# A change to a kernel

A Trainium2 kernel in raw Bass. Each change is traced through the code before it is run; then its result is given, and at the end why.

## The inputs

From the reference program:

~~~python
D_MODEL = 2048
BATCH = 1
SEQ = 512
DEPTH = 1
N_META = 16
MIX_WIDTH = D_MODEL
RWKV_WIDTH = MIX_WIDTH // 2
RWKV_HEAD_DIM = 64
RWKV_HEADS = RWKV_WIDTH // RWKV_HEAD_DIM
RWKV_LORA_W = 64
RWKV_LORA_A = 64
RWKV_SHIFT_COLS = 3 * RWKV_WIDTH + RWKV_LORA_W + RWKV_LORA_A
RWKV_COLS = RWKV_SHIFT_COLS + RWKV_WIDTH
DIFF_WIDTH = MIX_WIDTH - RWKV_WIDTH
DIFF_HEAD_DIM = 64
DIFF_V_DIM = 2 * DIFF_HEAD_DIM
DIFF_HEADS = DIFF_WIDTH // DIFF_V_DIM
DIFF_COLS = 4 * DIFF_WIDTH
IN_COLS = RWKV_COLS + DIFF_COLS
ROPE_THETA = 10000.0
Q_BLOCK = 128
NORM_EPS = 1e-6
GN_EPS = 64e-5
SUBLN_EPS = 1e-5
kernel_name = "hymba_rwkv7_diffattn_hybrid"
_drawn_inputs = setup_inputs
def setup_inputs(seed: int = 0) -> dict:
    key = jax.random.key(seed)
    ks = jax.random.split(key, 24)
    f32 = jnp.float32
    nrm = lambda k, shape, s: jax.random.normal(k, shape, f32) * s
    H, Dh = RWKV_HEADS, RWKV_HEAD_DIM
    return {
        "x": nrm(ks[0], (BATCH, SEQ, D_MODEL), 1.0),
        "meta_tokens": nrm(ks[1], (N_META, D_MODEL), 1.0),
        "pre_norm_w": 1.0 + nrm(ks[2], (DEPTH, D_MODEL), 0.05),
        "w_in": nrm(ks[3], (DEPTH, D_MODEL, IN_COLS), D_MODEL ** -0.5),
        "rwkv_mu": jax.random.uniform(ks[4], (DEPTH, RWKV_SHIFT_COLS), f32, 0.0, 1.0),
        "rwkv_w0": jax.random.uniform(ks[5], (DEPTH, RWKV_WIDTH), f32, -3.0, 1.0),
        "rwkv_w_up": nrm(ks[6], (DEPTH, RWKV_LORA_W, RWKV_WIDTH), 0.1),
        "rwkv_a0": nrm(ks[7], (DEPTH, RWKV_WIDTH), 0.1),
        "rwkv_a_up": nrm(ks[8], (DEPTH, RWKV_LORA_A, RWKV_WIDTH), 0.1),
        "rwkv_k_k": 0.85 + nrm(ks[9], (DEPTH, RWKV_WIDTH), 0.05),
        "rwkv_k_a": 1.0 + nrm(ks[10], (DEPTH, RWKV_WIDTH), 0.05),
        "rwkv_r_k": nrm(ks[11], (DEPTH, H, Dh), 0.1),
        "rwkv_gn_w": 1.0 + nrm(ks[12], (DEPTH, RWKV_WIDTH), 0.05),
        "rwkv_gn_b": nrm(ks[13], (DEPTH, RWKV_WIDTH), 0.01),
        "diff_lam_q1": nrm(ks[14], (DEPTH, DIFF_HEAD_DIM), 0.1),
        "diff_lam_k1": nrm(ks[15], (DEPTH, DIFF_HEAD_DIM), 0.1),
        "diff_lam_q2": nrm(ks[16], (DEPTH, DIFF_HEAD_DIM), 0.1),
        "diff_lam_k2": nrm(ks[17], (DEPTH, DIFF_HEAD_DIM), 0.1),
        "diff_subln_w": 1.0 + nrm(ks[18], (DEPTH, DIFF_V_DIM), 0.05),
        "w_out": nrm(ks[19], (DEPTH, MIX_WIDTH, D_MODEL), MIX_WIDTH ** -0.5),
        "post_norm_w": 1.0 + nrm(ks[20], (DEPTH, D_MODEL), 0.05),
    }
def setup_inputs(seed=0):
    import zlib
    import numpy as np
    out = dict(_drawn_inputs(seed))
    spreads = {}
    factors = {'rwkv_k_k': 200.0,
     'rwkv_gn_b': 35.274,
     'diff_lam_q1': 200.0,
     'diff_subln_w': 9.322,
     'rwkv_a0': 4.271,
     'rwkv_k_a': 3.654,
     'rwkv_gn_w': 3.952,
     'diff_lam_q2': 3.097}
    for name, (base, spread) in spreads.items():
        noise = np.random.default_rng([zlib.crc32(name.encode()), seed]).standard_normal(out[name].shape)
        drawn = base * np.exp(spread * noise) if base else spread * noise
        out[name] = __import__('jax').numpy.asarray(drawn.astype(out[name].dtype))
    for name, factor in factors.items():
        out[name] = (out[name] * factor).astype(out[name].dtype)
    return out
~~~

## The kernel

This version passes the check below. Parts that the changes do not touch are left out, as marked.

~~~python
import math
import numpy as np
import concourse.bass as bass
from concourse import mybir
from contextlib import ExitStack
F32 = mybir.dt.float32
F32R = mybir.dt.float32r
F16 = mybir.dt.float16
ALU = mybir.AluOpType
ACT = mybir.ActivationFunctionType
AX = mybir.AxisListType.X
P = 128
D = 2048
SEQ = 512
META = 16
L = SEQ + META
KT = D // P
RW = 1024
NP_ = RW // P
HD = 64
CH = 64
PAD = CH - META
TP = PAD + L
NC = TP // CH
TG = 5
TPX = TG * P
GC = 3
NG = NC // GC
UK = 4
UPT = KT // UK
RING = 4
AHEAD = 3
LORA_COL = 3 * RW
G_COL = LORA_COL + P
ATT_COL = G_COL + RW
TILE_COLS = {"rwkv": (RW, 2 * RW, 0, G_COL),
             "attn": (ATT_COL, ATT_COL + RW, ATT_COL + 2 * RW, ATT_COL + 3 * RW)}
FULL = {"rwkv": (True, True, True, False), "attn": (False, True, True, False)}
N_TILES = 1 + 4 * 2 * NP_
EDGE = 248
TURN = 512 - META - 3 * P
EPS, GN_EPS, SUB_EPS = 1e-6, 64e-5, 1e-5
LAM0 = 0.8 - 0.6 * math.exp(0.0)
C_DECAY = math.exp(-0.5)
NEG = -3.0e38
PC = {}
# ... lines 47 to 51 left out
N_PAR = _n
NORM_ORDER = (4, 0, 1, 2, 3)
# ... lines 54 to 79 left out
LEVELS = 6
# ... lines 81 to 87 left out
def hybrid_layer(nc, x, meta_tokens, pre_norm_w, w_in, rwkv_mu, rwkv_w0, rwkv_w_up, rwkv_a0, rwkv_a_up,
# ... lines 89 to 91 left out
    with ctx:
        def sb(name, shape, dt=F32):
            return ctx.enter_context(nc.sbuf_tensor(name, shape, dt))
        def sem(name):
            return ctx.enter_context(nc.semaphore(name))
        hn_hi = sb("hn_hi", [P, KT, L], F32R)
        hn_lo = sb("hn_lo", [P, KT, L], F32R)
        w_raw = sb("w_raw", [P, RING, UK * P])
        w_hi = sb("w_hi", [P, RING, UK * P], F32R)
        w_lo = sb("w_lo", [P, RING, UK * P], F32R)
# ... lines 102 to 114 left out
        xk = sb("xk", [P, TP])
        xv = sb("xv", [P, TP])
# ... lines 117 to 121 left out
        ARENA = 16184
        arena = sb("arena", [P, ARENA])
        taken = {}
        def carve(stage, name, n, dt=F32):
            at = taken.get(stage, 0)
            words = n if dt is F32 else n // 2
            taken[stage] = at + words
            assert taken[stage] <= ARENA, (stage, name, taken[stage])
            v = arena[:, at:at + words]
            return v if dt is F32 else v.bitcast(dt)
# ... lines 132 to 149 left out
        def two(name, n, dt=F32):
            return [carve("rwkv", f"{name}{b}", n, dt) for b in range(2)]
# ... lines 152 to 174 left out
        def beside(*pair):
            three = [v.rearrange("p (c t) -> p c t", c=GC) for v in pair]
            return three, [v[:, :, 0:P] for v in three], [v[:, :, P:] for v in three]
# ... lines 178 to 183 left out
        lam_in = carve("start", "lam_in", 4 * HD)
        lam_p = carve("start", "lam_p", HD)
        lam_s = carve("start", "lam_s", 4)
        norm_s = carve("start", "norm_s", 16)
        junk = carve("start", "junk", D)
        junk_d = carve("start", "junk_d", D)
        taken["attn"] = 2 * SEQ + 16
        cos_t = carve("attn", "cos_t", L)
        sin_t = carve("attn", "sin_t", L)
        q_rot = carve("attn", "q_rot", SEQ)
        kr = carve("attn", "kr", L)
        vt = carve("attn", "vt", TG * P)
        rt1 = carve("attn", "rt1", L)
        q_swap = carve("attn", "q_swap", SEQ)
        k_swap = carve("attn", "k_swap", L)
        prob = [carve("attn", f"prob{m}", L) for m in range(2)]
        attn_t = carve("attn", "attn_t", TG * P)
        o_sb = carve("attn", "o_sb", SEQ)
        o_sq = carve("attn", "o_sq", P)
        at_max = carve("attn", "at_max", 2)
        at_neg = carve("attn", "at_neg", 2)
        at_sum = carve("attn", "at_sum", 2)
        at_inv = carve("attn", "at_inv", 2)
        at_var = carve("attn", "at_var", 4)
        at_pow = carve("attn", "at_pow", 4)
        post_b = carve("end", "post_b", D)
        x_again = [carve("end", f"x_again{b}", D) for b in range(4)]
        sq_junk = carve("end", "sq_junk", SEQ)
        sq_sum = carve("end", "sq_sum", 16)
        sq_tot = carve("end", "sq_tot", 8)
        xin = big[:].rearrange("p (t d) -> p t d", t=4)
        ymix = big[:].rearrange("p (k t) -> p k t", k=KT)
        proj_out = xin
        def c32v(name):
            at, w = C32[name]
            return c32[:, at:at + w]
        def c16v(k):
            return c16[:, k * P:(k + 1) * P]
        ident, ident16 = c32v("ident"), c16v(0)
        inside = c16[:, (1 + LEVELS) * P:]
        level_masks = c16[:, P:(1 + LEVELS) * P].rearrange("p (l t) -> p l t", l=LEVELS)
        tiles = [ctx.enter_context(nc.psum_tensor(f"tile{b}", [P, 1024], F32)) for b in range(2)]
        ma = ctx.enter_context(nc.psum_tensor("ma", [P, 1024], F32))
        mb = ctx.enter_context(nc.psum_tensor("mb", [P, 1024], F32))
        S = {}
        def s(name):
            if name not in S:
                S[name] = sem(name)
            return S[name]
        arrived = [sem(f"arrived{b}") for b in range(RING)]
        block = ctx.enter_context(nc.Block())
        INV_AT, INV_SPAN, INV_STEPS = 12.5, 16.8, 15.19
        CHAIN_LAG, CHAIN_SPAN, CHAIN_STEPS = 0.18, 16, 11
        LATE_AT, LATE_SPAN = 4.97, 7.71
        GN_AT = 10.68
        BONUS_AT = 24
        GATE_AT = 24
        STAGE_DVE = (3.8, 5.03, 6, 6.7, 8.0, 8.58)
        LORA_LAG = 4
        LORA_AT = 0.8
        SQ_AT = 60
        LEVEL_1, LEVEL_2 = 1.6, 3.92
        LAST_COLS = (slice(0, SEQ), slice(SEQ, D))
        def inv_at(g, step):
            return INV_AT + INV_SPAN * g + INV_SPAN * step / INV_STEPS
        def chain_at(g, step, late, work="rwkv"):
            if late:
                return (LATE_AT if work == "rwkv" else 0.5) + LATE_SPAN * step / CHAIN_STEPS
            return INV_AT + INV_SPAN * (g + 1) + CHAIN_LAG + CHAIN_SPAN * step / CHAIN_STEPS
        def groups_so_far(i, g, late=0):
            return i * NG + (g + 1 - NG * (1 + late))
        def chunks_so_far(i, ch, late=0):
            return i * NC + (ch + 1 - NC * (1 + late))
        def rwkv_work(i, work, gn, stage, group_norm, inverse, chain):
            gens = []
            if gn:
                gens += [chain(i, NG - 1, 1, work, gn), group_norm(i, work)]
            if work == "rwkv":
                gens.append(stage(i, gn))
                for g in range(NG):
                    if g < NG - 1:
                        gens.append(chain(i, g, 0, work, gn))
                    gens.append(inverse(i, g))
            return gens
        def gn_at(work):
            return GN_AT if work == "rwkv" else 8.5
        def attn_stage_at(gn):
            return 12 if gn else 0
        def attn_at(gn, qi):
            return 20.5 + 12.2 * qi if gn else 6.5 + 13.0 * qi
        def mixed(i):
            return ymix[:, i, :]
        def column(table, at, i):
            return table[:, at + i:at + i + 1]
        def out_banks(n):
            a, b = (tiles[0], tiles[1]) if n % 2 == 0 else (ma, mb)
            return [a[:, 0:512], a[:, 512:1024], b[:, 0:512], b[:, 512:1024]]
        def squares(act, n):
            for t in range(4):
                if t < 3:
                    act.wait_ge(s("rows_done"), 3 * n + t + 1)
                else:
                    act.wait_ge(s("unit_used"), UPT * N_TILES + KT * (n + 1))
                if n + t:
                    act.wait_ge(s("out_sq"), 4 * n + t)
                nc.scalar.activation(sq_junk, out_banks(n)[t], ACT.Square,
                                     accum_out=sq_sum[:, 4 * t + n:4 * t + n + 1]).then_inc(s("out_sq"), 1)
        def upto(gens, place):
            while True:
                due = [g for g in gens if g[1] is not None and g[1] <= place]
                if not due:
                    return
                g = min(due, key=lambda g: g[1])
                g[1] = next(g[0], None)
        def begin(*gens):
            return [[g, next(g, None)] for g in gens]
        def unit_of(i, k):
            return i * 16 + (UPT + k)
        class Steps:
            def __init__(self, eng, name):
                self.eng, self.sm, self.n = eng, s(name), 0
            def __call__(self, ins):
                self.n += 1
                ins.then_inc(self.sm, 1)
                self.eng.wait_ge(self.sm, self.n)
            def quiet(self, ins):
                self.n += 1
                ins.then_inc(self.sm, 1)
            def clear(self):
                if self.n:
                    self.eng.wait_ge(self.sm, self.n)
                    self.eng.sem_clear(self.sm)
                self.n = 0
        ITER = ([("rwkv", None, False), ("rwkv", "rwkv", False)] + [("rwkv", "rwkv", True)] * (NP_ - 2)
                + [("attn", "rwkv", True), ("attn", "attn", True)] + [("attn", "attn", False)] * (NP_ - 2)
                + [(None, "attn", False)])
        def iterations(body):
            for i, (proj, work, gn) in enumerate(ITER):
                body(i, proj, work, gn)
        @block.sync
        def _(sp):
            xs = x[0].rearrange("(t p) d -> p t d", p=P)
            sp.dma_start(xm[0:META, :], meta_tokens).then_inc(s("meta_in"), 16)
            for t in range(4):
                sp.dma_start(xin[:, t, :], xs[:, t, :]).then_inc(s(f"x_in{t}"), 16)
            sp.dma_start(c32[:], c32_dram).then_inc(s("const_in"), 16)
            sp.dma_start(par_rows[0:25, :], rwkv_mu[0].rearrange("(r c) -> r c", c=P)).then_inc(s("par_in"), 16)
            for name, src in (("w0", rwkv_w0[0]), ("a0", rwkv_a0[0]), ("k_k", rwkv_k_k[0]), ("k_a", rwkv_k_a[0]),
                              ("gn_w", rwkv_gn_w[0]), ("gn_b", rwkv_gn_b[0]),
# ... lines 333 to 335 left out
                sp.dma_start(par_rows[PC[name]:PC[name] + rows, :],
                             src.rearrange("(r c) -> r c", c=P)).then_inc(s("par_in"), 16)
            def load_unit(slot, col, rows0):
                src = w_in[0, rows0:rows0 + UK * P, col].rearrange("(k p) c -> p k c", p=P)
                sp.dma_start(w_raw[:, slot, :].rearrange("p (k c) -> p k c", k=UK),
                             src).then_inc(arrived[slot], 16)
            for h in range(UPT):
                load_unit(h, slice(LORA_COL, LORA_COL + P), h * UK * P)
            sp.dma_start(c16[:], c16_dram).then_inc(s("const16_in"), 16)
            for n, v in enumerate((lam_q1, lam_k1, lam_q2, lam_k2)):
                sp.dma_start(lam_in[:, n * HD:(n + 1) * HD],
                             v[0:1, :].broadcast_to([P, HD])).then_inc(s("lam_in"), 16)
            def body(i, proj, work, gn):
                if proj is None:
                    return
                first = 0 if proj == "rwkv" else NP_
                for k in range(16):
                    if k == 9 and i == 9:
                        sp.wait_ge(s("s_taken"), NP_ * NC)
                        sp.wait_ge(s("y_done"), NP_ * NG)
                        sp.dma_start(cos_t, rope_dram[:, 0:L]).then_inc(s("rope_in"), 16)
                        sp.dma_start(sin_t, rope_dram[:, L:2 * L]).then_inc(s("rope_in"), 16)
                    lora_next = k == 7 and proj == "rwkv"
                    q, h = divmod(k, UPT)
                    at = i * P + (TILE_COLS[proj][q] - first * P)
                    col = slice(at, at + P)
                    sp.wait_ge(s("lo_done"), unit_of(i, k) - (RING - 1))
                    if lora_next and i == 0:
                        sp.wait_ge(s("zeroed"), 1)
                    elif lora_next:
                        sp.wait_ge(s("z_done"), i)
                        sp.wait_ge(s("a_done"), i)
                    load_unit(h, col, h * UK * P)
                    if lora_next:
                        c = slice(i * P, (i + 1) * P)
                        sp.dma_start(wu[0:HD, :], rwkv_w_up[0, :, c]).then_inc(s("lora_w_in"), 16)
                        sp.dma_start(au[HD:P, :], rwkv_a_up[0, :, c]).then_inc(s("lora_w_in"), 16)
            iterations(body)
            def out_units(n, features=range(KT)):
                for k in features:
                    src = w_out[0, k * P:(k + 1) * P, n * SEQ:(n + 1) * SEQ]
                    sp.wait_ge(s("lo_done"), n * KT + (UPT * N_TILES + k - (RING - 1)))
                    sp.dma_start(w_raw[:, k % RING, :], src
                                 ).then_inc(arrived[k % RING], 16)
            out_units(0)
            out_units(1, range(0, RING))
            sp.wait_ge(s("o_made"), NP_)
            sp.dma_start(post_b, post_norm_w[0:1, :].broadcast_to([P, D])).then_inc(s("post_in"), 16)
            out_units(1, range(RING, KT))
            for t in range(4):
                sp.dma_start(x_again[t], xs[:, t, :]).then_inc(s("x_back"), 16)
            for n in range(2, 4):
                out_units(n)
            outs = out[0].rearrange("(t p) d -> p t d", p=P)
            for h, cols in enumerate(LAST_COLS):
                for t in range(4):
                    if t < 3:
                        sp.wait_ge(s("out_made"), 3 * h + t + 1)
                    else:
                        sp.wait_ge(s("out_made_pool"), h + 1)
                    sp.dma_start(outs[:, t, cols], proj_out[:, t, cols]).then_inc(s("out_stored"), 16)
            sp.wait_ge(s("out_stored"), 16 * 8)
        @block.tensor
        def _(pe):
            mm = nc.tensor.matmul
            def feature_tile(o, slot, h, kk_, full, gens=(), place=0):
                kt = h * UK + kk_
                cols = slice(kk_ * P, (kk_ + 1) * P)
                parts = (((EDGE, 0, L // 2), (512, L // 2, L // 2)) if full else ((0, META, SEQ),))
                for part, (w, t) in enumerate(((w_hi, hn_hi), (w_hi, hn_lo), (w_lo, hn_hi))):
                    if part:
                        upto(gens, place - 1 + part / 3)
                    for at, tok, n in parts:
                        last = mm(o[:, at:at + n], w[:, slot, cols], t[:, kt, tok:tok + n],
                                  start=(kt == 0 and w is w_hi and t is hn_hi),
                                  stop=(kt == KT - 1 and w is w_lo))
                return last
# ... lines 413 to 418 left out
            for k in range(KT + LORA_LAG):
# ... lines 420 to 429 left out
                if k >= LORA_LAG:
                    h, c = divmod(k - LORA_LAG, UK)
                    pe.wait_ge(s("hn_lo_made"), k - LORA_LAG + 1)
                    pe.wait_ge(s("lo_done"), h + 1)
                    last = feature_tile(tiles[0], h, h, c, True)
                    if c == UK - 1:
                        last.then_inc(s("unit_used"), 1)
            pe.wait_ge(s("const16_in"), 16)
            def gn_pe(i, work):
# ... lines 439 to 443 left out
                pe.wait_ge(s("s_taken"), n * NC)
                mm(mb[:, 0:SEQ], c32v("centre"), ysum, start=True, stop=True).then_inc(s("centre_done"), 1)
                yield gn_at(work) + 4
                pe.wait_ge(s("centre_taken"), n * 2)
# ... lines 448 to 598 left out
            def attn_stage_pe(i, gn):
                n = i - NP_
                at = attn_stage_at(gn)
                yield at
                if gn:
                    pe.wait_ge(s("inv_taken"), NP_ * NG)
                else:
                    pe.wait_ge(s("o_made"), n - 1)
                pe.wait_ge(s("tile_freed"), i * 4)
                for m in range(4):
                    nc.tensor.transpose(ma[:, m * P:(m + 1) * P], xr[:, m * P:(m + 1) * P], ident)
                nc.tensor.transpose(ma[0:META, 512:512 + P], xr[:, 512:L], ident).then_inc(s("vt_turned"), 1)
# ... lines 611 to 655 left out
            def out_feature(n, k, gens=()):
                banks = out_banks(n)
                pe.wait_ge(s("lo_done"), UPT * N_TILES + n * KT + k + 1)
                if n == 0:
                    pe.wait_ge(s("y_lo"), k + 1)
                for t in range(4):
                    y = slice(t * P, (t + 1) * P)
                    mm(banks[t], hn_hi[:, k, y], w_hi[:, k % RING, :], start=(k == 0), stop=False)
                    mm(banks[t], hn_hi[:, k, y], w_lo[:, k % RING, :], start=False, stop=False)
                    last = mm(banks[t], hn_lo[:, k, y], w_hi[:, k % RING, :], start=False, stop=(k == KT - 1))
                    if t == 3:
                        last.then_inc(s("unit_used"), 1)
                    elif k == KT - 1:
                        last.then_inc(s("rows_done"), 1)
                    upto(gens, 4 * k + t)
            def body(i, proj, work, gn):
                gens = rwkv_work(i, work, gn, stage_pe, gn_pe, inv_pe, chain_pe)
                if work == "attn":
                    gens += [attn_stage_pe(i, gn), attn_pe(i, gn)]
                gens = begin(*gens)
                if proj is None:
                    upto(gens, -1)
                    pe.wait_ge(s("tile_freed"), N_TILES)
                    for k in range(KT - 1):
                        out_feature(0, k, gens)
# ... lines 681 to 683 left out
                for k in range(16):
                    q, h = divmod(k, UPT)
                    if proj is not None:
                        u = unit_of(i, k)
                        g = i * 4 + (q + 1)
                        if h == 0 and (i or q):
                            pe.wait_ge(s("tile_freed"), g - 1)
                        pe.wait_ge(s("lo_done"), u + 1)
                    for c in range(UK):
                        if proj is not None:
                            last = feature_tile(tiles[(q + 1) % 2], h, h, c, FULL[proj][q],
                                                gens if work == "rwkv" else (), k * UK + c)
                            if c == UK - 1:
                                last.then_inc(s("unit_used"), 1)
                        upto(gens, k * UK + c)
                upto(gens, 1000)
            iterations(body)
            pe.wait_ge(s("o_made"), NP_)
            for n in range(1, 4):
                if n >= 2:
                    pe.wait_ge(s("out_taken"), 4 * (n - 1))
                for k in range(KT):
                    out_feature(n, k)
        @block.scalar
        def _(act):
            A = nc.scalar.activation
            steps = Steps(act, "act_step")
            def split_hi(u, slot, turn):
                act.wait_ge(arrived[slot], turn * 16)
                if u >= RING:
                    act.wait_ge(s("unit_used"), u - (RING - 1))
                nc.scalar.copy(w_hi[:, slot, :], w_raw[:, slot, :]).then_inc(s("hi_done"), 1)
            for n, t in enumerate((4, 0, 2)):
                act.wait_ge(s(f"x_in{t}" if t < 4 else "meta_in"), 16)
                if n:
                    act.wait_ge(s("norm_sq"), n)
# ... lines 720 to 723 left out
            for k in range(KT):
                act.wait_ge(s("x_turned"), k + 1)
                o = (ma, mb)[k % 2]
                A(hn_hi[:, k, :], o[:, TURN:TURN + L], ACT.Copy,
                  scale=par[:, PC["pre"] + k:PC["pre"] + k + 1]).then_inc(s("hn_hi_made"), 1)
                if k < UPT:
                    split_hi(k, k, 1)
# ... lines 731 to 736 left out
            split_hi(UPT + AHEAD, (UPT + AHEAD) % RING, 2)
            act.wait_ge(s("unit_used"), UPT)
            act.wait_ge(s("zeroed"), 1)
            A(lora[:, PAD:TP], tiles[0][:, EDGE:EDGE + L], ACT.Copy, scale=om_mu[:, 24:25]).then_inc(s("lora_base"), 1)
            act.wait_ge(s("tile_freed"), 1)
            A(lora[0:HD, PAD:TP], lora[0:HD, PAD:TP], ACT.Tanh).then_inc(s("lora_made"), 1)
            def swap_halves(f):
                swap, src, w = ((q_swap, xk, SEQ), (k_swap, xv, L))[f]
                for rows in range(0, P, HD // 2):
                    other = rows ^ (HD // 2)
                    A(swap[rows:rows + HD // 2, 0:w], src[other:other + HD // 2, 0:w],
                      ACT.Copy).then_inc(s("swapped"), 1)
            def tile_act(i, proj, work, gn):
                if proj == "rwkv":
                    for q, (xt, mu) in enumerate(((xk, 8), (xv, 16), (xr, 0))):
# ... lines 752 to 755 left out
                        A(xt[:, PAD:TP], tiles[(q + 1) % 2][:, EDGE:EDGE + L], ACT.Copy,
                          scale=column(om_mu, mu, i)).then_inc(s("x_based"), 1)
                elif work == "attn":
                    for f in range(2):
                        yield 20.8 if gn and f == 0 else 16 * f + 16.3
                        act.wait_ge(s("tile_freed"), i * 4 + (f + 2))
                        act.wait_ge(s("roped"), (i - NP_) * 2 + (f - 1))
                        swap_halves(f)
# ... lines 764 to 766 left out
            def sq_act(i, work):
                yield SQ_AT
                act.wait_ge(s("tile_freed"), i * 4 + 2)
                if work == "rwkv":
                    act.wait_ge(s("bonus_taken"), i)
                act.wait_ge(s("zeroed"), 1)
                A(rkp[:, 0:TP], xk[:], ACT.Square, scale=column(par, PC["k_k"], i)).then_inc(s("sq_made"), 1)
            def gn_act(i, work):
                n = i - 1
                yield gn_at(work) + 2.5
                act.wait_ge(s("centre_done"), n)
                act.wait_ge(s("tile_freed"), i * 4 + 1)
                A(t512, mb[:, 0:SEQ], ACT.Copy).then_inc(s("centre_taken"), 1)
                A(t512b, mb[:, 0:SEQ], ACT.Square).then_inc(s("centre_taken"), 1)
                yield gn_at(work) + 6
                act.wait_ge(s("gn_powed"), n)
                A(t512b.rearrange("p (m d) -> p m d", d=HD), gn_pow.unsqueeze(2).broadcast_to([P, 8, HD]),
                  ACT.Copy).then_inc(s("gn_spread"), 1)
# ... lines 785 to 808 left out
                act.wait_ge(s("tile_freed"), i * 4 - 1)
# ... lines 810 to 822 left out
                act.wait_ge(s("tile_freed"), i * 4 + 1)
                A(gate2[:], gate[:], ACT.Copy).then_inc(s("gate_moved"), 1)
            def inv_act(i, g):
                b = g % 2
                n = groups_so_far(i, g)
                W = GC * P
# ... lines 829 to 861 left out
            def attn_act(i, gn):
# ... lines 863 to 867 left out
                        act.wait_ge(s("tile_freed"), i * 4 - 1)
# ... lines 869 to 877 left out
                else:
                    act.wait_ge(s("o_made"), n - 1)
                act.wait_ge(s("tile_freed"), i * 4 + 1)
                A(gate2[:], gate[:], ACT.Copy).then_inc(s("gate_moved"), 1)
                for qi in range(4):
                    base = attn_at(gn, qi)
# ... lines 884 to 894 left out
                    steps.quiet(A(attn_t[:, 0:w], ma[:, 0:w], ACT.Copy))
                    A(attn_t[0:META, 512:512 + P], ma[0:META, 512:512 + P], ACT.Copy).then_inc(s("at_taken"), 1)
                    yield base + 11.5
                    act.wait_ge(s("o_taken"), c)
                    A(o_sq, o_sb[:, qi * P:(qi + 1) * P], ACT.Square,
                      accum_out=at_var[:, qi:qi + 1]).then_inc(s("o_squared"), 1)
            def split_y_act():
                act.wait_ge(s("unit_used"), UPT * N_TILES)
                for k in range(KT):
                    yield max(4 * k - 7, -1) if k < KT - 1 else 200
                    act.wait_ge(s("y_made" if k < NP_ else "o_made"), k % NP_ + 1)
                    A(hn_hi[:, k, 0:SEQ], ymix[:, k, :], ACT.Copy).then_inc(s("y_hi"), 1)
            def body(i, proj, work, gn):
                gens = rwkv_work(i, work, gn, stage_act, gn_act, inv_act, chain_act)
                if work == "attn":
# ... lines 910 to 920 left out
                    upto(gens, k * UK + 3)
                upto(gens, 1000)
                steps.clear()
            iterations(body)
            for n in range(1, 4):
                for k in range(KT):
                    u = UPT * N_TILES + n * KT + k + AHEAD
                    if u < UPT * N_TILES + 4 * KT:
                        split_hi(u, u % RING, u // RING + 1)
                    if k == 1:
                        squares(act, n - 1)
            squares(act, 3)
            act.wait_ge(s("out_taken"), 16)
            act.wait_ge(s("tot_powed"), 1)
            for cols in LAST_COLS:
                v = proj_out[:, 3, cols]
                A(v, v, ACT.Copy, scale=sq_tot[:, 7:8]).then_inc(s("out_scaled"), 1)
        @block.gpsimd
        def _(pool):
            T = nc.gpsimd.tensor_tensor
            def split_lo(u, slot):
                pool.wait_ge(s("hi_done"), u + 1)
                T(w_lo[:, slot, :], w_raw[:, slot, :], w_hi[:, slot, :].bitcast(F32),
                  ALU.subtract).then_inc(s("lo_done"), 1)
            nc.gpsimd.memset(power[:], -0.5).then_inc(s("power_made"), 1)
            pool.wait_ge(s("power_made"), 1)
            for n, t in enumerate(NORM_ORDER):
                rows = P if t < 4 else META
                pool.wait_ge(s("norm_var"), n + 1)
                T(norm_s[0:rows, 10 + t:11 + t], norm_s[0:rows, 5 + t:6 + t], power[0:rows, 0:1],
                  ALU.pow).then_inc(s("norm_pow"), 1)
            for u in range(UPT + AHEAD):
                split_lo(u, u % RING)
            def powed(done, out_, in_, w, name, n):
                pool.wait_ge(s(done), n)
                T(out_[:, 0:w], in_[:, 0:w], power[:, 0:w], ALU.pow).then_inc(s(name), 1)
            def stage_pool(i):
                yield 2
                powed("n2_taken", kk_pow, kk_small, 2 * TG, "kk_powed", i)
            def gn_pool(i, work):
                yield gn_at(work) + 5
                powed("var_taken", gn_pow, gn_small, 8, "gn_powed", i - 1)
            def attn_pool(i, gn):
                yield attn_at(gn, 3) + 12.7
                powed("ovar_taken", at_pow, at_var, 4, "o_powed", i - NP_)
            def body(i, proj, work, gn):
                gens = []
                if work == "rwkv":
                    gens.append(stage_pool(i))
                if gn:
                    gens.append(gn_pool(i, work))
                if work == "attn":
                    gens.append(attn_pool(i, gn))
                gens = begin(*gens)
                for k in range(16):
                    split_lo(unit_of(i, k + AHEAD), (k + AHEAD) % RING)
                    upto(gens, k * UK + 3)
                upto(gens, 1000)
            iterations(body)
            for u in range(UPT * N_TILES + KT + AHEAD, UPT * N_TILES + 4 * KT):
                split_lo(u, u % RING)
            powed("tot_made", sq_tot[:, 4:8], sq_tot[:, 0:4], 4, "tot_powed", 1)
            pool.wait_ge(s("x_back"), 64)
            for h, cols in enumerate(LAST_COLS):
                pool.wait_ge(s("out_scaled"), h + 1)
                T(proj_out[:, 3, cols], proj_out[:, 3, cols], x_again[3][:, cols], ALU.add
                  ).then_inc(s("out_made_pool"), 1)
        @block.vector
        def _(dve):
            V = nc.vector
            steps = Steps(dve, "dve_step")
            TT, STT, TS = V.tensor_tensor, V.scalar_tensor_tensor, V.tensor_scalar
            def token_rows(t):
                return xin[:, t, :] if t < 4 else xm[0:META, :]
            def variance(t):
                rows = P if t < 4 else META
                TS(norm_s[0:rows, 5 + t:6 + t], norm_s[0:rows, t:t + 1], 1.0 / D, EPS, ALU.mult,
                   ALU.add).then_inc(s("norm_var"), 1)
            def squares_here(t):
                dve.wait_ge(s(f"x_in{t}"), 16)
                if t == 3:
                    dve.wait_ge(s("norm_sq_dve"), 1)
                STT(junk_d, token_rows(t), 1.0, token_rows(t), ALU.mult, ALU.mult,
                    accum_out=norm_s[:, t:t + 1]).then_inc(s("norm_sq_dve"), 1)
            def scaled(n, t):
                rows = P if t < 4 else META
                dve.wait_ge(s("norm_pow"), n + 1)
                v = token_rows(t)
                TS(v, v, norm_s[0:rows, 10 + t:11 + t], None, ALU.mult).then_inc(s("x_scaled"), 1)
            dve.wait_ge(s("norm_sq"), 1)
            variance(4)
# ... lines 1012 to 1063 left out
                lora[:, PAD + 1:TP], ALU.mult, ALU.add).then_inc(s("tile_freed"), 1)
            def tile_dve(i, proj, work, gn):
                for q in range(3):
                    yield 20 if q == 0 and gn and work == "attn" else 16 * q + 15.6
                    o = tiles[(q + 1) % 2]
                    xt = (xk, xv, xr)[q]
                    if proj == "rwkv":
                        dve.wait_ge(s("x_based"), i * 3 + (q + 1))
                        STT(xt[:, PAD + 1:TP], o[:, EDGE:EDGE + L - 1], column(par, (8, 16, 0)[q], i),
                            xt[:, PAD + 1:TP], ALU.mult, ALU.add).then_inc(s("tile_freed"), 1)
                    else:
                        dve.wait_ge(s("unit_used"), i * 16 + (8 + 4 * q))
                        if work == "rwkv":
                            dve.wait_ge(s("bonus_taken" if q == 1 else "pads_made"), NP_)
                            dve.wait_ge(s("vpad_made"), 2 * NP_)
                        else:
                            if q < 2:
                                dve.wait_ge(s("roped"), (i - NP_) * 2 + (q - 1))
                            else:
                                dve.wait_ge(s("vt_turned"), i - NP_)
                        full = FULL[proj][q]
                        n, at = (L, EDGE) if full else (SEQ, 0)
                        V.tensor_copy(xt[:, 0:n], o[:, at:at + n]).then_inc(s("tile_freed"), 1)
                yield 63.6
                dve.wait_ge(s("gate_tanh"), i + 1)
                STT(gate[:], tanh_g[:], 1.0, tiles[0][:, 0:SEQ], ALU.add, ALU.mult).then_inc(s("tile_freed"), 1)
# ... lines 1090 to 1155 left out
            def inv_dve(i, g):
                b = g % 2
                n = groups_so_far(i, g)
                W = GC * P
# ... lines 1160 to 1164 left out
                dve.wait_ge(s("ab_done"), n)
                TT(b_in[b], ma3, masks, ALU.mult).then_inc(s("ab_taken"), 1)
                dve.wait_ge(s("ab_taken"), n)
                ab32 = ab_in[b]
# ... lines 1169 to 1173 left out
                TT(g3(xt16), g3(xt16), ident16.unsqueeze(1).broadcast_to([P, GC, P]),
                   ALU.add).then_inc(s("first_made"), 1)
                yield inv_at(g, 1.5)
                dve.wait_ge(s("kb_done"), n)
                TT(k_in[b], ma3, masks, ALU.mult).then_inc(s("kb_taken"), 1)
                yield inv_at(g, LEVEL_1)
                level(1, l4[:, 0]).then_inc(s("level_1_made"), 1)
                for l in range(1, LEVELS):
                    yield inv_at(g, 1.7 + 2 * l)
                    dve.wait_ge(s("zz_done"), n * 5 + (l - 5))
                    TT(g3(z16), g3(ma[:, 512:512 + W]), ident16.unsqueeze(1).broadcast_to([P, GC, P]),
                       ALU.add).then_inc(s("zz_taken"), 1)
                    if l == 1:
                        yield inv_at(g, LEVEL_2)
                        for l2 in range(2, LEVELS):
                            level(l2, l4[:, l2 - 1])
                        TT(g3(ab_lo), ab32, g3(ab_hi), ALU.subtract).then_inc(s("levels_made"), 1)
                    yield inv_at(g, 2.7 + 2 * l)
                    dve.wait_ge(s("xt_done"), n * 5 + (l - 5))
# ... lines 1193 to 1197 left out
                dve.wait_ge(s("r_done"), n)
                TT(g3(r16), g3(ma[:, 512:512 + W]), ab32, ALU.add).then_inc(s("r_taken"), 1)
                yield inv_at(g, 14.7)
                dve.wait_ge(s("inv_done"), n)
                V.tensor_copy(t_t[b], ma[:, 0:W]).then_inc(s("inv_taken"), 1)
            def chain_dve(i, g, late, work, gn):
                for c in range(GC):
                    ch = g * GC + c
                    m = chunks_so_far(i, ch, late)
                    yield chain_at(g, 0.8 + 3 * c, late, work)
                    dve.wait_ge(s("g_done"), m)
                    V.tensor_copy(g_sb, mb[:, 0:P]).then_inc(s("g_taken"), 1)
                    yield chain_at(g, 1.8 + 3 * c, late, work)
                    dve.wait_ge(s("u_done"), m)
                    V.tensor_copy(u_sb, mb[:, 0:P]).then_inc(s("u_taken"), 1)
                    yield chain_at(g, 2.8 + 3 * c, late, work)
                    dve.wait_ge(s("s_done"), m)
                    dve.wait_ge(s("s_scaled"), m)
                    STT(state, mb[:, 0:P], w_end[:, ch:ch + 1], state0, ALU.mult, ALU.add).then_inc(s("s_taken"), 1)
            def attn_dve(i, gn):
                n = i - NP_
                at = attn_stage_at(gn)
                yield 9.3 if gn else at - 0.5
                if gn:
                    dve.wait_ge(s("s_taken"), NP_ * NC)
                    dve.wait_ge(s("y_taken"), NP_ * NG)
                    V.memset(at_max, 0.0).then_inc(s("arena_freed"), 1)
                yield 15 if gn else at - 0.3
                if gn:
                    dve.wait_ge(s("arena_freed"), 1)
                    dve.wait_ge(s("rope_in"), 32)
                if not gn:
                    dve.wait_ge(s("roped"), n * 2 - 2)
                dve.wait_ge(s("tile_freed"), i * 4 - 1)
                steps.quiet(TT(rt1[:, 0:SEQ], xk[:, 0:SEQ], cos_t[:, META:L], ALU.mult))
                dve.wait_ge(s("swapped"), n * 8 - 4)
                steps(TT(q_swap, q_swap, sin_t[:, META:L], ALU.mult))
                TT(q_rot, rt1[:, 0:SEQ], q_swap, ALU.add).then_inc(s("roped"), 1)
                yield 19.2 if gn else at + 0.2
                dve.wait_ge(s("roped"), n * 2 - 1)
                steps.quiet(TT(rt1, xv[:, 0:L], cos_t, ALU.mult))
                dve.wait_ge(s("swapped"), n * 8)
                steps(TT(k_swap, k_swap, sin_t, ALU.mult))
                TT(kr, rt1, k_swap, ALU.add).then_inc(s("roped"), 1)
                for qi in range(4):
                    base = attn_at(gn, qi)
                    c = n * 4 + (qi - 3)
                    at = EDGE if qi == 3 else 0
                    width = META + (qi + 1) * P
                    for m, o in ((0, ma), (1, mb)):
                        yield base + 1 + m
                        dve.wait_ge(s("score_done"), c * 2 + (m - 1))
                        d = o[:, at + width - P:at + width]
                        steps(TT(d, d, c32v("causal"), ALU.add))
                        steps(V.reduce_max(at_max[:, m:m + 1], o[:, at:at + width], AX))
                        TS(at_neg[:, m:m + 1], at_max[:, m:m + 1], -HD ** -0.5, None,
                           ALU.mult).then_inc(s("neg_made"), 1)
                    yield base + 5
                    dve.wait_ge(s("exp_made"), c * 2)
                    steps(V.reciprocal(at_inv, at_sum))
                    steps(TT(at_inv[:, 1:2], at_inv[:, 1:2], lam[:], ALU.mult))
                    steps(TS(prob[1][:, 0:width], prob[1][:, 0:width], at_inv[:, 1:2], None, ALU.mult))
                    STT(prob[0][:, 0:width], prob[0][:, 0:width], at_inv[:, 0:1], prob[1][:, 0:width], ALU.mult,
                        ALU.subtract).then_inc(s("combined"), 1)
                    yield base + 11
                    dve.wait_ge(s("pv_done"), c)
                    V.tensor_copy(o_sb[:, qi * P:(qi + 1) * P], mb[:, 0:P]).then_inc(s("o_taken"), 1)
                at = attn_at(gn, 3)
                yield at + 12.5
                dve.wait_ge(s("o_squared"), n * 4)
                TS(at_var, at_var, 1.0 / P, SUB_EPS, ALU.mult, ALU.add).then_inc(s("ovar_taken"), 1)
                yield at + 13
                dve.wait_ge(s("o_powed"), n)
                o3 = o_sb.rearrange("p (m d) -> p m d", m=4)
                TT(o3, o3, at_pow.unsqueeze(2).broadcast_to([P, 4, P]), ALU.mult).then_inc(s("o_scaled"), 1)
                yield at + 14.5
                dve.wait_ge(s("o_turned"), n)
                dve.wait_ge(s("gate_moved"), i)
                STT(mixed(i - 1), gate2[:], gate_sub[:], ma[:, 0:SEQ], ALU.mult, ALU.mult).then_inc(s("o_made"), 1)
            def split_y_dve():
                for k in range(KT):
                    yield max(4 * k - 7, -1) + 0.1 if k < KT - 1 else 200
                    dve.wait_ge(s("y_hi"), k + 1)
                    TT(hn_lo[:, k, 0:SEQ], ymix[:, k, :], hn_hi[:, k, 0:SEQ].bitcast(F32),
                       ALU.subtract).then_inc(s("y_lo"), 1)
            def body(i, proj, work, gn):
                gens = rwkv_work(i, work, gn, stage_dve, gn_dve, inv_dve, chain_dve)
                if work == "attn":
                    gens.append(attn_dve(i, gn))
                gens.append(tile_dve(i, proj, work, gn) if proj is not None else split_y_dve())
                upto(begin(*gens), 1000)
                steps.clear()
            steps.clear()
            iterations(body)
            dve.wait_ge(s("post_in"), 16)
            for n in range(4):
                cols = slice(n * SEQ, (n + 1) * SEQ)
                for t in range(4):
                    dve.wait_ge(s("out_sq"), 4 * n + t + 1)
                    TT(proj_out[:, t, cols], out_banks(n)[t], post_b[:, cols], ALU.mult).then_inc(s("out_taken"), 1)
            steps(V.reduce_sum(sq_tot[:, 0:4], sq_sum.rearrange("p (t n) -> p t n", n=4), AX))
            TS(sq_tot[:, 0:4], sq_tot[:, 0:4], 1.0 / D, EPS, ALU.mult, ALU.add).then_inc(s("tot_made"), 1)
            dve.wait_ge(s("tot_powed"), 1)
            dve.wait_ge(s("out_taken"), 16)
            dve.wait_ge(s("x_back"), 64)
            for cols in LAST_COLS:
                for t in range(3):
                    STT(proj_out[:, t, cols], proj_out[:, t, cols], sq_tot[:, 4 + t:5 + t], x_again[t][:, cols],
                        ALU.mult, ALU.add).then_inc(s("out_made"), 1)
INPUTS = ("x", "meta_tokens", "pre_norm_w", "w_in", "rwkv_mu", "rwkv_w0", "rwkv_w_up", "rwkv_a0", "rwkv_a_up",
          "rwkv_k_k", "rwkv_k_a", "rwkv_r_k", "rwkv_gn_w", "rwkv_gn_b", "diff_lam_q1", "diff_lam_k1",
          "diff_lam_q2", "diff_lam_k2", "diff_subln_w", "w_out", "post_norm_w")
def kernel(**inputs):
    import concourse.bacc as bacc
    from concourse.bass_utils import run_bass_kernel_spmd
    nc = bacc.Bacc("TRN2", target_bir_lowering=False, num_devices=1)
    arrays, args = {}, []
    tables = dict(zip(("table_f32", "table_f16", "table_rope"), constants()))
    for name, a in [(n, inputs[n]) for n in INPUTS] + list(tables.items()):
        a = np.ascontiguousarray(a)
        arrays[name] = a
        args.append(nc.dram_tensor(name, a.shape, mybir.dt.from_np(a.dtype), kind="ExternalInput").ap())
    out = nc.dram_tensor("out", (1, SEQ, D), F32, kind="ExternalOutput").ap()
# ... lines 1321 to 1324 left out
~~~

## The check

Each version is built for the chip and then run in the instruction-level simulator with its race detector on. The run must end, and the outputs must be finite and agree with the reference within bounds. A version can fail by a data race, a semaphore race, a deadlock, NaN or inf, wrong values, a read of memory that it has not written, or a refusal by the build. The simulator fills memory that was never written with NaN and refuses most reads of bytes that still belong to an earlier tile.

## Change 1, to the kernel above

~~~diff
--- before.py
+++ after.py
@@ -193,7 +193,7 @@
         q_rot = carve("attn", "q_rot", SEQ)
         kr = carve("attn", "kr", L)
         vt = carve("attn", "vt", TG * P)
-        rt1 = carve("attn", "rt1", L)
+        turned_cos = [carve("attn", f"turned_cos{f}", n) for f, n in enumerate((SEQ, L))]
         q_swap = carve("attn", "q_swap", SEQ)
         k_swap = carve("attn", "k_swap", L)
         prob = [carve("attn", f"prob{m}", L) for m in range(2)]
@@ -211,6 +211,7 @@
         sq_junk = carve("end", "sq_junk", SEQ)
         sq_sum = carve("end", "sq_sum", 16)
         sq_tot = carve("end", "sq_tot", 8)
+        sq_three = carve("end", "sq_three", 4)
         xin = big[:].rearrange("p (t d) -> p t d", t=4)
         ymix = big[:].rearrange("p (k t) -> p k t", k=KT)
         proj_out = xin
@@ -238,12 +239,13 @@
         GN_AT = 10.68
         BONUS_AT = 24
         GATE_AT = 24
+        ROPE_AT = (26, 39.5)
         STAGE_DVE = (3.8, 5.03, 6, 6.7, 8.0, 8.58)
         LORA_LAG = 4
         LORA_AT = 0.8
         SQ_AT = 60
         LEVEL_1, LEVEL_2 = 1.6, 3.92
-        LAST_COLS = (slice(0, SEQ), slice(SEQ, D))
+        LAST_COLS = [[slice(0, D)]] * 3 + [[slice(0, D // 2), slice(D // 2, D)]]
         def inv_at(g, step):
             return INV_AT + INV_SPAN * g + INV_SPAN * step / INV_STEPS
         def chain_at(g, step, late, work="rwkv"):
@@ -280,7 +282,7 @@
             return [a[:, 0:512], a[:, 512:1024], b[:, 0:512], b[:, 512:1024]]
         def squares(act, n):
             for t in range(4):
-                if t < 3:
+                if t < 3 or n == 3:
                     act.wait_ge(s("rows_done"), 3 * n + t + 1)
                 else:
                     act.wait_ge(s("unit_used"), UPT * N_TILES + KT * (n + 1))
@@ -387,14 +389,13 @@
             for n in range(2, 4):
                 out_units(n)
             outs = out[0].rearrange("(t p) d -> p t d", p=P)
-            for h, cols in enumerate(LAST_COLS):
-                for t in range(4):
-                    if t < 3:
-                        sp.wait_ge(s("out_made"), 3 * h + t + 1)
-                    else:
-                        sp.wait_ge(s("out_made_pool"), h + 1)
+            made = 0
+            for t in range(4):
+                for cols in LAST_COLS[t]:
+                    made += 1
+                    sp.wait_ge(s("out_made"), made)
                     sp.dma_start(outs[:, t, cols], proj_out[:, t, cols]).then_inc(s("out_stored"), 16)
-            sp.wait_ge(s("out_stored"), 16 * 8)
+            sp.wait_ge(s("out_stored"), 16 * made)
         @block.tensor
         def _(pe):
             mm = nc.tensor.matmul
@@ -702,8 +703,18 @@
             for n in range(1, 4):
                 if n >= 2:
                     pe.wait_ge(s("out_taken"), 4 * (n - 1))
-                for k in range(KT):
+                for k in range(KT if n < 3 else KT - RING):
                     out_feature(n, k)
+            banks = out_banks(3)
+            for t in range(4):
+                y = slice(t * P, (t + 1) * P)
+                for k in range(KT - RING, KT):
+                    if t == 0:
+                        pe.wait_ge(s("lo_done"), UPT * N_TILES + 3 * KT + k + 1)
+                    mm(banks[t], hn_hi[:, k, y], w_hi[:, k % RING, :], start=False, stop=False)
+                    mm(banks[t], hn_hi[:, k, y], w_lo[:, k % RING, :], start=False, stop=False)
+                    last = mm(banks[t], hn_lo[:, k, y], w_hi[:, k % RING, :], start=False, stop=(k == KT - 1))
+                last.then_inc(s("rows_done"), 1)
         @block.scalar
         def _(act):
             A = nc.scalar.activation
@@ -930,11 +941,6 @@
                     if k == 1:
                         squares(act, n - 1)
             squares(act, 3)
-            act.wait_ge(s("out_taken"), 16)
-            act.wait_ge(s("tot_powed"), 1)
-            for cols in LAST_COLS:
-                v = proj_out[:, 3, cols]
-                A(v, v, ACT.Copy, scale=sq_tot[:, 7:8]).then_inc(s("out_scaled"), 1)
         @block.gpsimd
         def _(pool):
             T = nc.gpsimd.tensor_tensor
@@ -979,12 +985,8 @@
             iterations(body)
             for u in range(UPT * N_TILES + KT + AHEAD, UPT * N_TILES + 4 * KT):
                 split_lo(u, u % RING)
-            powed("tot_made", sq_tot[:, 4:8], sq_tot[:, 0:4], 4, "tot_powed", 1)
-            pool.wait_ge(s("x_back"), 64)
-            for h, cols in enumerate(LAST_COLS):
-                pool.wait_ge(s("out_scaled"), h + 1)
-                T(proj_out[:, 3, cols], proj_out[:, 3, cols], x_again[3][:, cols], ALU.add
-                  ).then_inc(s("out_made_pool"), 1)
+            for t in range(4):
+                powed("tot_made", sq_tot[:, 4 + t:5 + t], sq_tot[:, t:t + 1], 1, "tot_powed", t + 1)
         @block.vector
         def _(dve):
             V = nc.vector
@@ -1214,6 +1216,18 @@
                     dve.wait_ge(s("s_done"), m)
                     dve.wait_ge(s("s_scaled"), m)
                     STT(state, mb[:, 0:P], w_end[:, ch:ch + 1], state0, ALU.mult, ALU.add).then_inc(s("s_taken"), 1)
+            def rope_parts(f, n):
+                src, swap, table = ((xk, q_swap, slice(META, L)), (xv, k_swap, slice(0, L)))[f]
+                w = table.stop - table.start
+                dve.wait_ge(s("tile_freed"), (n + NP_) * 4 + f - 2)
+                dve.wait_ge(s("roped"), n * 2 + f - 2)
+                steps.quiet(TT(turned_cos[f], src[:, 0:w], cos_t[:, table], ALU.mult))
+                dve.wait_ge(s("swapped"), n * 8 + 4 * f - 4)
+                steps(TT(swap, swap, sin_t[:, table], ALU.mult))
+            def next_rope(i):
+                for f in range(2):
+                    yield ROPE_AT[f]
+                    rope_parts(f, i + 1 - NP_)
             def attn_dve(i, gn):
                 n = i - NP_
                 at = attn_stage_at(gn)
@@ -1226,19 +1240,12 @@
                 if gn:
                     dve.wait_ge(s("arena_freed"), 1)
                     dve.wait_ge(s("rope_in"), 32)
-                if not gn:
-                    dve.wait_ge(s("roped"), n * 2 - 2)
-                dve.wait_ge(s("tile_freed"), i * 4 - 1)
-                steps.quiet(TT(rt1[:, 0:SEQ], xk[:, 0:SEQ], cos_t[:, META:L], ALU.mult))
-                dve.wait_ge(s("swapped"), n * 8 - 4)
-                steps(TT(q_swap, q_swap, sin_t[:, META:L], ALU.mult))
-                TT(q_rot, rt1[:, 0:SEQ], q_swap, ALU.add).then_inc(s("roped"), 1)
-                yield 19.2 if gn else at + 0.2
-                dve.wait_ge(s("roped"), n * 2 - 1)
-                steps.quiet(TT(rt1, xv[:, 0:L], cos_t, ALU.mult))
-                dve.wait_ge(s("swapped"), n * 8)
-                steps(TT(k_swap, k_swap, sin_t, ALU.mult))
-                TT(kr, rt1, k_swap, ALU.add).then_inc(s("roped"), 1)
+                    rope_parts(0, n)
+                TT(q_rot, turned_cos[0], q_swap, ALU.add).then_inc(s("roped"), 1)
+                yield 19.2 if gn else at - 0.2
+                if gn:
+                    rope_parts(1, n)
+                TT(kr, turned_cos[1], k_swap, ALU.add).then_inc(s("roped"), 1)
                 for qi in range(4):
                     base = attn_at(gn, qi)
                     c = n * 4 + (qi - 3)
@@ -1284,26 +1291,46 @@
                 gens = rwkv_work(i, work, gn, stage_dve, gn_dve, inv_dve, chain_dve)
                 if work == "attn":
                     gens.append(attn_dve(i, gn))
+                    if proj is not None:
+                        gens.append(next_rope(i))
                 gens.append(tile_dve(i, proj, work, gn) if proj is not None else split_y_dve())
                 upto(begin(*gens), 1000)
                 steps.clear()
             steps.clear()
             iterations(body)
             dve.wait_ge(s("post_in"), 16)
-            for n in range(4):
+            def taken_out(n, t):
                 cols = slice(n * SEQ, (n + 1) * SEQ)
-                for t in range(4):
-                    dve.wait_ge(s("out_sq"), 4 * n + t + 1)
-                    TT(proj_out[:, t, cols], out_banks(n)[t], post_b[:, cols], ALU.mult).then_inc(s("out_taken"), 1)
-            steps(V.reduce_sum(sq_tot[:, 0:4], sq_sum.rearrange("p (t n) -> p t n", n=4), AX))
-            TS(sq_tot[:, 0:4], sq_tot[:, 0:4], 1.0 / D, EPS, ALU.mult, ALU.add).then_inc(s("tot_made"), 1)
-            dve.wait_ge(s("tot_powed"), 1)
-            dve.wait_ge(s("out_taken"), 16)
-            dve.wait_ge(s("x_back"), 64)
-            for cols in LAST_COLS:
-                for t in range(3):
+                dve.wait_ge(s("out_sq"), 4 * n + t + 1)
+                TT(proj_out[:, t, cols], out_banks(n)[t], post_b[:, cols], ALU.mult).then_inc(s("out_taken"), 1)
+            def total(t):
+                dve.wait_ge(s("out_sq"), 12 + t + 1)
+                TS(sq_tot[:, t:t + 1], sq_sum[:, 4 * t + 3:4 * t + 4], 1.0 / D, sq_three[:, t:t + 1], ALU.mult,
+                   ALU.add).then_inc(s("tot_made"), 1)
+            def rows_out(t):
+                dve.wait_ge(s("tot_powed"), t + 1)
+                dve.wait_ge(s("out_taken"), 12 + t + 1)
+                for cols in LAST_COLS[t]:
                     STT(proj_out[:, t, cols], proj_out[:, t, cols], sq_tot[:, 4 + t:5 + t], x_again[t][:, cols],
                         ALU.mult, ALU.add).then_inc(s("out_made"), 1)
+            for n in range(3):
+                for t in range(4):
+                    taken_out(n, t)
+            steps(V.reduce_sum(sq_three, sq_sum.rearrange("p (t n) -> p t n", n=4)[:, :, 0:3], AX))
+            steps(TS(sq_three, sq_three, 1.0 / D, EPS, ALU.mult, ALU.add))
+            dve.wait_ge(s("x_back"), 64)
+            total(0)
+            taken_out(3, 0)
+            rows_out(0)
+            total(1)
+            taken_out(3, 1)
+            total(2)
+            rows_out(1)
+            taken_out(3, 2)
+            total(3)
+            rows_out(2)
+            taken_out(3, 3)
+            rows_out(3)
 INPUTS = ("x", "meta_tokens", "pre_norm_w", "w_in", "rwkv_mu", "rwkv_w0", "rwkv_w_up", "rwkv_a0", "rwkv_a_up",
           "rwkv_k_k", "rwkv_k_a", "rwkv_r_k", "rwkv_gn_w", "rwkv_gn_b", "diff_lam_q1", "diff_lam_k1",
           "diff_lam_q2", "diff_lam_k2", "diff_subln_w", "w_out", "post_norm_w")
~~~

### Trace

1. The diff, hunk by hunk.
   - Carve: `rt1` (L words) becomes `turned_cos[0]` (512) and `turned_cos[1]` (528) in the attn arena.
   - Carve: `sq_three`, 4 words, in the end arena.
   - `ROPE_AT = (26, 39.5)` is added; `LAST_COLS` becomes a list per token tile.
   - `squares`: for n == 3, t == 3 now waits on `rows_done`.
   - sync: stores wait on `out_made` alone, 5 stores.
   - tensor: the last 4 features of n = 3 run token tile by token tile, each with a `rows_done` increment.
   - scalar: the final scaling (`out_scaled`) goes, with its waits on `out_taken` and `tot_powed`.
   - gpsimd: four one-column pows on `tot_powed`; the final add, its `x_back` and `out_scaled` waits and `out_made_pool` go.
   - vector: `rope_parts` and `next_rope` are added; `attn_dve` uses `rope_parts`; `body` appends `next_rope(i)`; the tail becomes `taken_out`, `total`, `rows_out`.

2. Space. The attn stage starts at 1040 words; with cos, sin, q_rot, kr, vt it reaches 3776; `turned_cos` takes it to 4816; the two swaps to 5856; prob, attn_t and o_sb to 8064; the rest is under 200 words. The end stage is 2048 + 8192 + 512 + 16 + 8 + 4 = 10780. Both are far below 16184, so the carve assertion closes this.

3. Which iterations run the new generator? `ITER` gives i = 0 (rwkv, None), 1 (no gn), 2 to 7, then 8 ("attn", "rwkv"), 9 ("attn", "attn", gn True), 10 to 15 ("attn", "attn", gn False), 16 (None, "attn"). `next_rope` is appended under `work == "attn"` with `proj is not None`, so i = 9 to 15, and it calls `rope_parts(f, i + 1 - NP_)`, so n = 2 to 8. For n = 1, `attn_dve` at i = 9 calls `rope_parts` itself, since gn is True.

4. The `tile_freed` threshold. The lora step increments once, then each iteration adds four (three copies and the gate). In iteration i the q = 0 copy brings it to 4i + 2, the q = 1 copy to 4i + 3. `(n + NP_) * 4 + f - 2` at n = i + 1 - 8 is 4i + 2 + f: 38 for f = 0 and 39 for f = 1 at i = 9. Those are exactly the copies into xk and xv. For n = 1 it is 34 and 35, reached in iteration 8. Does DVE emit the copies before the waits? `tile_dve` at i = 9 yields 20 for q = 0 and 31.6 for q = 1; `next_rope` yields 26 and 39.5. The copies come first. This threshold holds.

5. The `swapped` threshold. Each `swap_halves` gives four increments. `n * 8 + 4 * f - 4` gives 4 and 8 for n = 1, then 12 and 16 for n = 2. `tile_act` at i = 9 calls `swap_halves` at places 20.8 and 32.3, for f = 0 and f = 1, with the copy waits 4i + f + 2 = 38 and 39. Its `roped` waits are (9 - 8) * 2 + f - 1 = 1 and 2. The swap for n = 1 lies in the partly left-out `attn_act`. The counts agree with the lines that are printed.

6. The `roped` threshold, first at n = 1. The printed increments are two per attention iteration, both on DVE: the `q_rot` add and the `kr` add in `attn_dve`. `rope_parts(0, 1)` waits for 1*2 + 0 - 2 = 0. Then `q_rot` raises `roped` to 1. `rope_parts(1, 1)` waits for 1*2 + 1 - 2 = 1, met. `kr` raises it to 2. The n = 1 trip works, because the q_rot add stands between the two calls.

7. Now `next_rope(9)`, n = 2. For f = 0 the wait is 2*2 + 0 - 2 = 2, met by the two adds of iteration 9 at places 15 and 19.2, before place 26. For f = 1 the wait is 2*2 + 1 - 2 = 3. Which instruction makes the third increment? It would be the `q_rot` add of `attn_dve` at i = 10. Between the two calls in `next_rope` there is only `yield ROPE_AT[f]`; no add.

8. Can that third increment come earlier in the stream? `body` ends with `upto(begin(*gens), 1000)`, which runs every generator of iteration 9 to its end, place 39.5 included, before `body(10, ...)` starts. So `dve.wait_ge(s("roped"), 3)` is emitted in iteration 9, and the only printed instruction that could satisfy it is emitted after it on the same queue. The Trainium skill's big-picture page says that each engine has its own instruction stream and program counter, so a wait in DVE's stream holds everything behind it there.

9. Could another engine raise `roped`? The printed code has `.then_inc(s("roped"), 1)` only on DVE's two adds; scalar only waits on it. The left-out part of attn_pe or attn_act is not visible, but the old code waited for n*2 - 2 at the start of an iteration and n*2 - 1 between the adds, and `tile_dve` waits for 2n - 1 and 2n. These are counts of exactly two per iteration, which another incrementer would disturb. At i = 9 the count therefore stays at 2 against a wait for 3. For i = 10 it would be 4 against 5, but that is never reached.

10. What happens around the stall. DVE stops after the first rope part for n = 2. The q = 2 copy at place 47.6 and the score work that `attn_dve` yields beyond 39.5 never issue. The tensor engine then waits on `tile_freed`, and scalar and gpsimd follow through the weight ring. Nothing frees DVE.

11. An earlier fault in iteration 9? The shifted attn buffers lie in arena words formerly held by the rwkv stage; DVE's `arena_freed` is set after `s_taken` of NP_ * NC and `y_taken` of NP_ * NG. `rope_parts(0, 1)` follows `dve.wait_ge(s("arena_freed"), 1)` and the `rope_in` wait for 32, so `cos_t` is written before it is read. The write of `turned_cos` is on DVE behind that wait. In the gn case the writes of q_swap are in left-out lines, whose conditions the diff leaves alone.

12. The tail, briefly. `rows_done` reaches 9 after n = 0 to 2 and then 10 to 13; `squares(act, 3)` waits for 10 to 13. `unit_used` for n = 3 rises by 12, to 260 + 60, and `split_hi` for the last unit 323 waits for 320. The `w_hi` slots are not reloaded after that. `tot_made` 1 to 4 pairs with four pows; `out_made` gets 1 + 1 + 1 + 2 = 5, which the five stores count. `sq_three` is behind `steps`. These places are sound, though never reached.

13. Weighing. One fault is found: the f = 1 wait inside `next_rope` asks for a `roped` value that only a later instruction of the same engine makes. It depends on no timing and is met at the first attention iteration. The forecast is a hang, with DVE stuck at `roped >= 3` in iteration 9.

Verdict before the run: it deadlocks (chance of passing: 3 in 100).

### Result

The version deadlocked.

~~~text
DeadlockException: Deadlock detected!
simulate(): machine quiescent with 21 timeline(s) still parked — deadlock:
  core 0 I-12883: parked on SemWait { wait: SyncWait { sync_type: semaphore, id: 194, ant_name: Some("o_taken"), wait_mode: sem_ge_imm, wait_value: Some(2), wait_reg: None }, receive_overhead_ns: 8 }
  core 0 I-14234: parked on SemWait { wait: SyncWait { sync_type: semaphore, id: 204, ant_name: Some("hi_done"), wait_mode: sem_ge_imm, wait_value: Some(164), wait_reg: None }, receive_overhead_ns: 35 }
[cut]
~~~

## Trying a fix

Steps 7 and 8 found it: `roped` stays at 2 against 3 at place 39.5. The parked `o_taken` wait for 2 needs iteration 9's second `o_taken` copy, at 43.7; `hi_done` at 164 is Pool's. The message is cut. Both halves need only the previous iteration's adds: `n * 2 - 2`.

~~~diff
--- before.py
+++ after.py
@@ -1221,5 +1221,5 @@
                 w = table.stop - table.start
                 dve.wait_ge(s("tile_freed"), (n + NP_) * 4 + f - 2)
-                dve.wait_ge(s("roped"), n * 2 + f - 2)
+                dve.wait_ge(s("roped"), n * 2 - 2)
                 steps.quiet(TT(turned_cos[f], src[:, 0:w], cos_t[:, table], ALU.mult))
                 dve.wait_ge(s("swapped"), n * 8 + 4 * f - 4)
~~~

At n = 2 both halves now wait for 2, which iteration 9's adds at 15 and 19.2 supply; later rounds follow alike. That count covers the last reads of both `turned_cos` buffers, and n = 1 has no earlier reader. The split buffers need no order between `q_rot` and the second product. The main risk is a fault in the tail, hidden so far: the strided `sq_sum` read beside the scalar engine's writes, and the new `out_made` and `rows_done` counts, which do add up. Chance of passing: 83 in 100.

The patched version passed the check.

The patched version passed the whole check, so the hang is gone and the tail that it hid runs too; it was not run on a chip. The patch cures the fault: both hoisted halves stay in `next_rope`. It gives up only the n = 1 wait between the `q_rot` add and the second product, which separate `turned_cos` buffers made needless.

## Why change 1 failed

A threshold on an engine's own semaphore has to count increments that stand earlier in that engine's stream; the rule rests on the code and on the skill's statement that each engine has its own instruction stream. Before the change both halves shared `rt1`, and the `n * 2 - 1` wait stood right behind the `q_rot` add that met it. A chip would hang too (not run).

The trace in hindsight. The forecast was right. Step 7 decided it, with step 8 showing the emission order. Step 10 is false: "The tensor engine then waits on `tile_freed`". By the stall `tile_freed` is 39, and the printed tensor waits on it at the starts of iteration 9's column tiles are for 36, 37, 38 and 39, all met; the wait for 40 belongs to iteration 10. Its "scalar and gpsimd follow through the weight ring" fits gpsimd alone: the printed scalar code waits on `o_taken`, outside the ring, and gpsimd then starves on `hi_done`. Step 5 rested on left-out `attn_act` lines for the n = 1 swap, step 9 on left-out lines for other `roped` increments, step 11 for the gn swap writes. The result settles step 9's doubt in practice; the pass of the patched version also bears out the tail in step 12.

To carry over. When work for the next iteration is hoisted into the current one, recount each wait: no increment that it needs may depend on an instruction that the same queue issues later. A threshold carried over from the old place can name just such an increment.
